# A change to a kernel

A Trainium2 kernel in Tile. Each change is traced through the code before it is run; then its result is given, and at the end why.

## The inputs

From the reference program:

~~~python
D_MODEL = 1024
BATCH = 1
SEQ = 512
DEPTH = 1
GM_GROUPS = 4
GM_DIM = 128
GM_WIDTH = GM_GROUPS * GM_DIM
GM_CHUNK = 128
GDN_HEADS = 4
GDN_DK = 128
GDN_DV = 128
GDN_QK_WIDTH = GDN_HEADS * GDN_DK
GDN_V_WIDTH = GDN_HEADS * GDN_DV
GDN_CONV = 4
GDN_CHUNK = 64
D_MIX = GM_WIDTH + GDN_V_WIDTH
IN_SPLITS = (GM_WIDTH, 2 * GM_WIDTH, 2 * GM_WIDTH + GDN_QK_WIDTH, 2 * GM_WIDTH + 2 * GDN_QK_WIDTH, 2 * GM_WIDTH + 2 * GDN_QK_WIDTH + GDN_V_WIDTH, 2 * GM_WIDTH + 2 * GDN_QK_WIDTH + 2 * GDN_V_WIDTH, 2 * GM_WIDTH + 2 * GDN_QK_WIDTH + 2 * GDN_V_WIDTH + GDN_HEADS)
IN_COLS = IN_SPLITS[-1] + GDN_HEADS
N_EXPERTS = 32
TOP_K = 4
D_FF = D_MODEL
SWIGLU_LIMIT = 7.0
SWIGLU_ALPHA = 1.702
MOE_BLOCK = 256
N_MOD = 6
EPS = 1e-6
kernel_name = 'hybrid_gmlp_gdn_moe_adaln'
_drawn_inputs = setup_inputs
def setup_inputs(seed: int = 0) -> dict:
    key = jax.random.key(seed)
    ks = jax.random.split(key, 24)
    L, D = DEPTH, D_MODEL
    def nrm(k, shape, s):
        return s * jax.random.normal(k, shape, jnp.float32)
    return {
        'x': nrm(ks[0], (BATCH, SEQ, D), 1.0),
        'c': nrm(ks[1], (BATCH, D), 1.0),
        'w_ada': nrm(ks[2], (L, D, N_MOD * D), 0.5 * D ** -0.5),
        'b_ada': nrm(ks[3], (L, N_MOD * D), 0.02),
        'norm1_w': 1.0 + nrm(ks[4], (L, D), 0.05),
        'w_in': nrm(ks[5], (L, D, IN_COLS), D ** -0.5),
        'gm_vnorm_w': 1.0 + nrm(ks[6], (L, GM_GROUPS, GM_DIM), 0.05),
        'gm_w_spatial': nrm(ks[7], (L, GM_GROUPS, GM_CHUNK, GM_CHUNK), GM_CHUNK ** -0.5),
        'gm_b_spatial': 1.0 + nrm(ks[8], (L, GM_GROUPS, GM_CHUNK), 0.1),
        'gdn_conv_w': nrm(ks[9], (L, GDN_CONV, 2 * GDN_QK_WIDTH + GDN_V_WIDTH), GDN_CONV ** -0.5),
        'gdn_a_log': jnp.log(jax.random.uniform(ks[10], (L, GDN_HEADS), jnp.float32, 1.0, 16.0)),
        'gdn_dt_bias': jnp.log(jnp.expm1(jax.random.uniform(ks[11], (L, GDN_HEADS), jnp.float32, 1e-3, 1e-1))),
        'gdn_onorm_w': 1.0 + nrm(ks[12], (L, GDN_DV), 0.05),
        'w_out': nrm(ks[13], (L, D_MIX, D), D_MIX ** -0.5),
        'norm2_w': 1.0 + nrm(ks[14], (L, D), 0.05),
        'w_router': nrm(ks[15], (L, D, N_EXPERTS), D ** -0.5),
        'b_router': nrm(ks[16], (L, N_EXPERTS), 0.01),
        'w_gu': nrm(ks[17], (L, N_EXPERTS, D, 2 * D_FF), D ** -0.5),
        'b_gu': nrm(ks[18], (L, N_EXPERTS, 2 * D_FF), 0.02),
        'w_down': nrm(ks[19], (L, N_EXPERTS, D_FF, D), D_FF ** -0.5),
        'b_down': nrm(ks[20], (L, N_EXPERTS, D), 0.02),
        'norm_f_w': 1.0 + nrm(ks[21], (D,), 0.05),
    }
def setup_inputs(seed=0):
    import zlib
    import numpy as np
    out = dict(_drawn_inputs(seed))
    spreads = {}
    factors = {'norm1_w': 2.702,
     'gm_vnorm_w': 6.891,
     'gm_b_spatial': 2.859,
     'gdn_dt_bias': 3.218,
     'gdn_onorm_w': 5.553,
     'b_router': 36.959,
     'b_gu': 47.136,
     'b_down': 56.497,
     'norm2_w': 6.921}
    for name, (base, spread) in spreads.items():
        noise = np.random.default_rng([zlib.crc32(name.encode()), seed]).standard_normal(out[name].shape)
        drawn = base * np.exp(spread * noise) if base else spread * noise
        out[name] = jnp.asarray(drawn.astype(out[name].dtype))
    for name, factor in factors.items():
        out[name] = (out[name] * factor).astype(out[name].dtype)
    return out
~~~

## The kernel

This version passes the check below. Parts that the changes do not touch are left out, as marked.

~~~python
from contextlib import ExitStack
import concourse.bass as bass
import concourse.tile as tile
from concourse import mybir
F32 = mybir.dt.float32
F32R = mybir.dt.float32r
BF16 = mybir.dt.bfloat16
I32 = mybir.dt.int32
U32 = mybir.dt.uint32
AF = mybir.ActivationFunctionType
OP = mybir.AluOpType
AX = mybir.AxisListType
PSUM = bass.MemoryType.PSUM
DRAM = bass.MemoryType.DRAM
P = 128
SEQ = 512
D = 1024
KC = D // P
NT = SEQ // P
NE = 32
TOPK = 4
EPS = 1e-6
NEG = -1e30
COL_U, COL_GV, COL_Q, COL_K, COL_V, COL_Z, COL_AB = 0, 512, 1024, 1536, 2048, 2560, 3072
N_CHUNK = 8
CH = 64
CAP = 512
UNIT = 64
N_RING = 13
N_W = 4
N_STAGE = 2
N_MS = 3
N_EARLY = 8
SPLIT_BUFS = 3
POOL_EVERY = 1000
def row_bcast(src, offset, n, parts=P):
    return bass.AP(tensor=src.tensor, offset=src.offset + offset, ap=[[0, parts], [1, n]])
def hybrid_block(tc, x, c, w_ada, b_ada, norm1_w, w_in, gm_vnorm_w, gm_w_spatial, gm_b_spatial,
# ... lines 39 to 41 left out
    V, S, G, T = nc.vector, nc.scalar, nc.gpsimd, nc.tensor
    top = ExitStack()
    const = top.enter_context(tc.tile_pool(name="const", bufs=1, side="left"))
    r0 = top.enter_context(tc.tile_pool(name="r0", bufs=1, side="left"))
    ry = ExitStack()
    yp = ry.enter_context(tc.tile_pool(name="yp", bufs=1, side="right"))
    pps = ExitStack()
    psB = pps.enter_context(tc.tile_pool(name="psB", bufs=8, space=PSUM))
    def show(name, t):
        if dbg is not None and name in dbg:
            nc.gpsimd.dma_start(dbg[name], t)
    def mm(o, l, r, start=True, stop=True):
        T.matmul(o, l, r, start=start, stop=stop, skip_group_check=True)
    def bank(shape=None):
        return psB.tile(shape or [P, 512], F32, name="bank", tag="bank")
    def rsqrt(dst, src, pool):
        shp = [P, src.free_size()]
        a = pool.tile(shp, F32, name=f"rs{shp[1]}", bufs=2)
        y = pool.tile(shp, F32, name=f"ry{shp[1]}", bufs=2)
        V.tensor_scalar(a.bitcast(I32), src.bitcast(I32), 1, None, op0=OP.logical_shift_right)
        V.tensor_scalar(y.bitcast(I32), a.bitcast(I32), -1.0, 1597463007.0, op0=OP.mult, op1=OP.add)
        for i in range(3):
            V.scalar_tensor_tensor(a, y, -0.5, y, op0=OP.mult, op1=OP.mult)
            V.tensor_tensor(a, a, src, op=OP.mult)
            V.scalar_tensor_tensor(dst if i == 2 else y, a, 1.5, y, op0=OP.add, op1=OP.mult)
    pro = ExitStack()
    pp = pro.enter_context(tc.tile_pool(name="pro", bufs=1, side="right", reuse_waits="tile"))
    pre = ExitStack()
    pq = pre.enter_context(tc.tile_pool(name="pre", bufs=1, side="right"))
    vt = pq.tile([125, P], F32, name="vt")
# ... lines 72 to 78 left out
    xts = [pq.tile([P, D], F32, name=f"x{t}") for t in range(NT)]
# ... lines 80 to 82 left out
    def load_ada1(half):
        for k in range(KC):
            w = pq.tile([P, 2, 512], F32, name="ada1", bufs=12)
            nc.sync.dma_start(w, w_ada[0, k * P:(k + 1) * P, 0:2048].rearrange(
                "p (s h c) -> p s h c", s=2, h=2)[:, :, half, :])
            ada1[half, k] = w
    load_ada1(0)
    jp = pp.tile([P, P], I32, name="jp")
    G.iota(jp, pattern=[[1, P]], base=0, channel_multiplier=-1)
    ident = const.tile([P, P], F32, name="ident")
    V.tensor_scalar(ident, jp, 0.0, None, op0=OP.is_equal)
    ones = pp.tile([P, P], F32, name="ones")
# ... lines 95 to 98 left out
    cols = const.tile([P, 125], F32, name="cols")
    V.tensor_copy(cols, cols_ps)
    c_act = const.tile([P, KC], F32, name="c_act")
    S.activation(c_act, cols[:, 0:8], AF.Silu)
    n1c, n2c, onc, bac = cols[:, 8:16], cols[:, 16:24], cols[:, 72:73], cols[:, 73:121]
    def convc(j, blk):
        return cols[:, 24 + j * 12 + blk:25 + j * 12 + blk]
    def load_half(src, i, mul=None):
        nk = src.shape[0] // P // 2
        w = pp.tile([P, 1024], F32, name="w", bufs=N_STAGE)
        w3 = w.rearrange("p (k c) -> p k c", k=nk)
        nc.sync.dma_start(w3, src[i * nk * P:(i + 1) * nk * P, :].rearrange("(k p) c -> p k c", p=P))
        if mul is not None:
            G.tensor_tensor(w3, w3, mul, op=OP.mult)
        hi = pp.tile([P, 1024], F32R, name="whi", bufs=N_W)
        lo = pp.tile([P, 1024], F32R, name="wlo", bufs=N_W)
        S.activation(hi, w, AF.Copy)
        G.tensor_tensor(lo, w, hi.bitcast(F32), op=OP.subtract)
        return hi.rearrange("p (k c) -> p k c", k=nk), lo.rearrange("p (k c) -> p k c", k=nk)
    def w_cols(c0):
        return w_in[0, :, c0:c0 + 256]
    def w_mix(part, f):
        return w_out[0, part * 512:(part + 1) * 512, f * 512:(f + 1) * 512]
# ... lines 122 to 128 left out
    def ahead(n):
        while len(ready) < min(n_used[0] + n, len(order)):
            src, i = order[len(ready)]
            f = len(ready) - n_in
            g1f = (f // 2) % 2
            ready.append(load_half(src, i, g1row[:, None, g1f * 512:(g1f + 1) * 512].to_broadcast([P, 2, 512])
                                   if f >= 0 else None))
    def take():
        ahead(3)
        n_used[0] += 1
        return ready[n_used[0] - 1]
    def proj_half(ps, w, i, j):
        hi, lo = w
        js = slice(j * P, (j + 1) * P)
        n = 0
        for a, b in ((hi, hhi), (lo, hhi), (hi, hlo)):
            for k in range(4):
                mm(ps, a[:, k, js], b[:, i * 4 + k, :], start=i == 0 and n == 0, stop=i == 1 and n == 11)
                n += 1
    hT = r0.tile([P, KC, SEQ], F32, name="hT", tag="f16")
    ss = pq.tile([P, NT], F32, name="ss")
    sq = pq.tile([P, D], F32, name="sq")
# ... lines 151 to 163 left out
    sel2 = const.tile([P, 2], F32, name="sel2")
    V.tensor_tensor(sel2[:, 0:1], ident[:, 0:1], ident[:, 32:33], op=OP.add)
    V.tensor_tensor(sel2[:, 1:2], ident[:, 64:65], ident[:, 96:97], op=OP.add)
    g1row = pp.tile([P, D], F32, name="g1row")
    g2f = r0.tile([P, D], F32, name="g2f")
    sh1 = const.tile([P, KC], F32, name="sh1")
    s1 = const.tile([P, KC], F32, name="s1")
    hhi = yp.tile([P, KC, SEQ], F32R, name="hhi", tag="hi16")
    hlo = yp.tile([P, KC, SEQ], F32R, name="hlo", tag="lo16")
    def modulate(half):
# ... lines 174 to 179 left out
        mrs = pq.tile([P, 512], F32, name="mrs")
# ... lines 181 to 206 left out
    gd = gds.enter_context(tc.tile_pool(name="gd", bufs=1, side="right", reuse_waits="tile"))
    ivs = ExitStack()
    iv = ivs.enter_context(tc.tile_pool(name="iv", bufs=1, side="right", reuse_waits="tile"))
    jp64 = gd.tile([P, CH], I32, name="jp64")
    V.tensor_copy(jp64[0:64, :], jp[0:64, 0:64])
    V.tensor_copy(jp64[64:128, :], jp[64:128, 64:128])
    tri64 = gd.tile([P, CH], F32, name="tri64")
    V.tensor_scalar(tri64, jp64, 0.0, None, op0=OP.is_ge)
    strict64 = gd.tile([P, CH], F32, name="strict64")
    V.tensor_scalar(strict64, jp64, 0.0, None, op0=OP.is_gt)
    id64 = gd.tile([P, CH], F32, name="id64")
    V.tensor_scalar(id64, jp64, 0.0, None, op0=OP.is_equal)
    mneg = gd.tile([P, CH], BF16, name="mneg")
    V.tensor_scalar(mneg, jp64, 0.0, NEG, op0=OP.is_lt, op1=OP.mult)
    ident_b = gd.tile([P, P], BF16, name="ident_b")
    V.tensor_copy(ident_b, ident)
    bd1 = gd.tile([P, P], F32, name="bd1")
# ... lines 224 to 226 left out
    tribd = gd.tile([P, P], F32, name="tribd")
    V.scalar_tensor_tensor(tribd, jp, 0.0, bd1, op0=OP.is_ge, op1=OP.mult)
    ii = gd.tile([P, 32], I32, name="ii")
    G.iota(ii, pattern=[[1, 32]], base=0, channel_multiplier=0)
    pi = gd.tile([P, 32], I32, name="pi")
    G.iota(pi, pattern=[[0, 32]], base=0, channel_multiplier=1)
    id32 = gd.tile([P, 32], F32, name="id32")
    lvl = gd.tile([P, 5, 32], F32, name="lvl")
    ta = gd.tile([P, 3, 32], I32, name="ta")
    V.tensor_scalar(ta[:, 2, :], pi, 31, None, op0=OP.bitwise_and)
    V.tensor_tensor(id32, ta[:, 2, :], ii, op=OP.is_equal)
    for n in range(5):
# ... lines 239 to 241 left out
        tb = gd.tile([P, 2, 32], F32, name="tb")
# ... lines 243 to 247 left out
    qm = gd.tile([P, 2], F32, name="qm")
# ... lines 249 to 252 left out
    def conv_silu(ps, blk, dst):
        t = gd.tile([P, SEQ], F32, name="cv", tag="cv", bufs=3)
        S.activation(t, ps, AF.Copy, scale=convc(3, blk))
        for j in (2, 1, 0):
            d = 3 - j
            V.scalar_tensor_tensor(t[:, d:SEQ], ps[:, 0:SEQ - d], convc(j, blk), t[:, d:SEQ],
                                   op0=OP.mult, op1=OP.add)
        S.activation(dst, t.rearrange("p (c i) -> p c i", i=CH), AF.Silu)
    def bc_col(a, n):
        return a[:, :, None].to_broadcast([P, a.shape[1], n])
    wab = gd.tile([P, KC, 8], F32, name="wab")
    S.dma_start(wab, w_in[0, :, COL_AB:COL_AB + 8].rearrange("(k p) c -> p k c", p=P))
    wab2 = gd.tile([P, KC, 16], F32R, name="wab2")
    S.activation(wab2[:, :, 0:8], wab, AF.Copy)
    V.tensor_tensor(wab2[:, :, 8:16], wab, wab2[:, :, 0:8].bitcast(F32), op=OP.subtract)
    alog = gd.tile([P, 2], F32, name="alog")
    dtb = gd.tile([P, 2], F32, name="dtb")
# ... lines 270 to 273 left out
    gcol = gd.tile([P, N_CHUNK, 2], F32, name="gcol")
    eg = gd.tile([P, N_CHUNK, 2], F32, name="eg")
    ed = gd.tile([P, N_CHUNK, 2], F32, name="ed")
    egl = gd.tile([P, 2, N_CHUNK, 2], F32, name="egl")
    ga = gd.tile([P, N_CHUNK, 2], F32, name="ga")
    beta = gd.tile([P, N_CHUNK, 2], F32, name="beta")
    gaf = ga.rearrange("p c h -> p (c h)")
    edf = ed.rearrange("p c h -> p (c h)")
    def gates():
        si = gd.tile([16, 2, 2, 2], I32, name="si")
        G.iota(si, pattern=[[1, 2], [4, 2], [2, 2]], base=0, channel_multiplier=0)
        sp = gd.tile([16, 8], I32, name="sp")
        G.iota(sp, pattern=[[0, 8]], base=0, channel_multiplier=1)
        V.tensor_scalar(sp, sp, 7, None, op0=OP.bitwise_and)
        sab = gd.tile([16, 2, 4], F32, name="sab")
# ... lines 289 to 294 left out
        abT = gd.tile([16, SEQ], F32, name="abT", tag="cv", bufs=3)
        V.tensor_copy(abT, ab_ps)
        yield
        abh = bank([P, N_CHUNK, 2, 2])
        for ch in range(N_CHUNK):
# ... lines 300 to 303 left out
        sm = gd.tile([P, 8, 16], F32, name="sm")
        def tmp(i):
            return sm[:, i, :].rearrange("p (c h) -> p c h", h=2)
# ... lines 307 to 319 left out
        nega = gd.tile([P, 2], F32, name="nega")
# ... lines 321 to 327 left out
        show("beta", beta)
        yield
        gp = bank([P, 4, 16])
        mm(gp[:, 0, :], tribd, gaf)
# ... lines 332 to 340 left out
    wsl = gd.tile([P, 4, P], F32, name="wsl", tag="cv", bufs=3)
    S.dma_start(wsl, gm_w_spatial[0].rearrange("g t s -> t g s"))
    wsT = gd.tile([P, 4, P], F32, name="wsT")
    trif = gd.tile([P, P], F32, name="trif")
    V.tensor_scalar(trif, jp, 0.0, None, op0=OP.is_ge)
    bsp = gd.tile([P, 4, P], F32, name="bsp")
    S.dma_start(bsp.rearrange("p a b -> p (a b)"), row_bcast(gm_b_spatial, 0, 512))
    sh2 = const.tile([P, KC], F32, name="sh2")
    s2 = const.tile([P, KC], F32, name="s2")
    S.dma_start(g1row, row_bcast(b_ada, 2 * D, D))
    S.dma_start(g2f, row_bcast(b_ada, 5 * D, D))
    adaw = r0.tile([P, 4, D], F32, name="adaw", tag="f16")
    def ada_rest():
# ... lines 354 to 356 left out
        def load():
            if steps and free:
                part, k = steps.pop(0)
                b = free.pop(0)
                nc.sync.dma_start(adaw[:, b, :], w_ada[0, k * P:(k + 1) * P, part * D:(part + 1) * D])
                buf[part, k] = b
        for part in range(2, 6):
            if part in (3,):
                mrow = bank()
                for k in range(0, KC, 2):
                    while free and steps:
                        load()
                    for q in range(2):
# ... lines 370 to 374 left out
                        free.append(buf[part, k + q])
                    yield
                mrs = gd.tile([P, 512], F32, name="mrs2", tag="cv", bufs=3)
                S.activation(mrs, mrow, AF.Copy)
# ... lines 379 to 383 left out
                if part == 4:
                    V.scalar_tensor_tensor(s2, s2, 1.0, n2c, op0=OP.add, op1=OP.mult)
                yield
                continue
            for k in range(KC):
                while free and steps:
                    load()
                b = buf[part, k]
                w = adaw[:, b, :]
                if k == 0:
                    acc, ab_ = w, b
                    S.activation(acc, acc, AF.Copy, scale=c_act[:, 0:1])
                else:
                    if k in (2,5):
                        S.activation(w, w, AF.Copy, scale=c_act[:, k:k + 1])
                        G.tensor_tensor(acc, acc, w, op=OP.add)
                    else:
                        V.scalar_tensor_tensor(acc, w, c_act[:, k:k + 1], acc, op0=OP.mult, op1=OP.add)
                    free.append(b)
                yield
            if part == 2:
                for half in range(2):
                    fs = slice(half * 512, (half + 1) * 512)
                    ps = bank()
                    mm(ps, ones, acc[:, fs])
                    V.tensor_tensor(g1row[:, fs], g1row[:, fs], ps, op=OP.add)
            elif part == 5:
                for half in range(2):
                    fs = slice(half * 512, (half + 1) * 512)
                    ps = bank()
                    mm(ps, ones, acc[:, fs])
                    V.tensor_tensor(g2f[:, fs], g2f[:, fs], ps, op=OP.add)
            else:
                ps = bank([P, KC])
                for i in range(KC):
                    mm(ps[:, i:i + 1], acc[:, i * P:(i + 1) * P], one_col)
                dst = sh2 if part == 3 else s2
                V.tensor_tensor(dst, ps, bac[:, part * 8:part * 8 + 8], op=OP.add)
                if part == 4:
                    V.scalar_tensor_tensor(s2, s2, 1.0, n2c, op0=OP.add, op1=OP.mult)
            free.append(ab_)
            yield
    background = ada_rest()
    def rep(m, n):
        return m[:, None, :].to_broadcast([P, n, m.shape[1]])
    kT = gd.tile([P, N_CHUNK, 2, 2, CH], F32, name="kT", tag="kz")
    qT = gd.tile([P, N_CHUNK, 2, 2, CH], F32, name="qT")
    vT = gd.tile([P, N_CHUNK, 2, 2, CH], F32, name="vT", tag="vo")
    def proj(use):
        ps = [bank() for _ in range(2)]
        for i in range(2):
            w = take()
            for j in range(2):
                proj_half(ps[j], w, i, j)
                if i:
                    late.append(lambda j=j: use(j, ps[j]))
                yield
    def conv_to(dst, hp, base):
        return lambda hb, ps: conv_silu(ps, base + hp * 2 + hb, dst[:, :, hp, hb, :])
    def first_fill():
        yield from proj(conv_to(qT, 1, 0))
        for hp in range(2):
            yield from proj(conv_to(vT, hp, 8))
    fill_from = [first_fill()]
    late = []
    n_back = 2
    def fill(n):
        for i in range(n):
            if fill_from:
                done = late[:]
                late.clear()
                if next(fill_from[0], fill_from) is fill_from:
                    fill_from.pop(0)
                for f in done:
                    f()
            for _ in range(n_back):
                next(background, None)
    man = tc.manual_schedule(engines={mybir.EngineType.SP})
    man.__enter__()
    gate_steps = gates()
    next(gate_steps)
    for f in range(3):
        w = take()
        for hb in range(2):
            proj_half(fps[f * 2 + hb], w, 1, hb)
            for g in late:
                g()
            late.clear()
            use = conv_to(*((kT, f, 4) if f < 2 else (qT, 0, 0)))
            late.append(lambda use=use, hb=hb, ps=fps[f * 2 + hb]: use(hb, ps))
            next(background, None)
            if f == 0 and hb == 0:
                next(gate_steps)
    next(gate_steps, None)
    fill(1)
    pw = bank([P, 4, P])
    for g in range(4):
        T.transpose(pw[:, g, :], wsl[:, g, :], ident)
    V.tensor_tensor(wsT, pw, rep(trif, 4), op=OP.mult)
    NC2 = N_CHUNK * 2
    gcf, egf = gcol.rearrange("p c h -> p (c h)"), eg.rearrange("p c h -> p (c h)")
    bef = beta.rearrange("p c h -> p (c h)")
    gt = iv.tile([P, NC2, CH], F32, name="gt", tag="gt")
    dec = gd.tile([P, NC2, CH], F32, name="dec")
    decs = iv.tile([P, NC2, CH], F32, name="decs", tag="xf")
    V.tensor_tensor(gt, bc_col(gaf, CH), rep(tri64, NC2), op=OP.mult)
    for g in range(2):
        gs = slice(g * 8, g * 8 + 8)
        gr = bank([P, 8, CH])
        mm(gr, ident_b, rep(mneg, 8), start=True, stop=False)
        mm(gr, bd1, gt[:, gs, :], start=False, stop=True)
        V.tensor_tensor(dec[:, gs, :], gr, bc_col(gcf[:, gs], CH), op=OP.subtract)
        S.activation(dec[:, gs, :], dec[:, gs, :], AF.Exp)
        G.tensor_tensor(decs[:, gs, :], dec[:, gs, :], rep(strict64, 8), op=OP.mult)
    ssk = gd.tile([P, 2, NC2], F32, name="ssk")
    nrm = gd.tile([P, 7, NC2], F32, name="nrm")
    rk, rq, rki, b2, brk, kd, bkd = (nrm[:, i, :] for i in range(7))
    mt = iv.tile([P, NC2, CH], F32, name="mt", tag="mt")
    scr = iv.tile([P, NC2, CH], F32, name="scr", tag="gt")
    for g in range(2):
        gs = slice(g * 8, g * 8 + 8)
        kk = bank([P, 8, CH])
        for c8 in range(8):
            ch, hp = divmod(g * 8 + c8, 2)
            for hb in range(2):
                mm(kk[hb * 64:hb * 64 + 64, c8, :], kT[:, ch, hp, hb, :], kT[:, ch, hp, hb, :])
        V.tensor_tensor(scr[:, gs, :], kk, rep(id64, 8), op=OP.mult)
        V.tensor_tensor(mt[:, gs, :], kk, decs[:, gs, :], op=OP.mult)
    V.tensor_reduce(ssk[:, 0, :], scr, axis=AX.X, op=OP.add)
    V.tensor_scalar(ssk[:, 0, :], ssk[:, 0, :], EPS, None, op0=OP.add)
    fill(1)
    rsqrt(rk, ssk[:, 0, :], gd)
    V.tensor_tensor(brk, bef, rk, op=OP.mult)
    V.tensor_tensor(b2, brk, rk, op=OP.mult)
    V.tensor_tensor(mt, mt, bc_col(b2, CH), op=OP.mult)
    V.tensor_tensor(rki, ssk[:, 0, :], rk, op=OP.mult)
    V.tensor_tensor(kd, edf, rk, op=OP.mult)
    V.tensor_tensor(bkd, brk, kd, op=OP.mult)
    fill(1)
    md = iv.tile([P, NC2, 32], F32, name="md")
    xtd = iv.tile([P, NC2, 32], F32, name="xtd")
    xd = iv.tile([P, NC2, 32], F32, name="xd")
    w1 = iv.tile([P, NC2, 32], F32, name="w1")
# ... lines 527 to 531 left out
    for n in range(4):
        ms.append(iv.tile([P, NC2, 32], F32, name="ms", bufs=N_MS))
        G.tensor_tensor(ms[n], md, rep(lvl[:, n + 1, :], NC2), op=OP.mult)
    def turn(gs):
        V.transpose(xd[:, gs, :].rearrange("p c i -> p (c i)"), xtd[:, gs, :].rearrange("p c i -> p (c i)"))
# ... lines 537 to 577 left out
    xf = iv.tile([P, NC2, CH], F32, name="xf", tag="xf")
# ... lines 579 to 584 left out
    xfe = iv.tile([P, NC2, CH], F32, name="xfe", tag="gt")
    xfv = gd.tile([P, NC2, CH], F32, name="xfv")
    V.tensor_tensor(xfe, xf, bc_col(egf, CH), op=OP.mult)
    V.tensor_tensor(xfv, xf, bc_col(rki, CH), op=OP.mult)
    while fill_from:
        fill(1)
    qkt = gd.tile([P, NC2, CH], F32, name="qkt")
    scr = iv.tile([P, NC2, CH], F32, name="scr2", tag="mt")
# ... lines 593 to 607 left out
    ktk = gd.tile([P, NC2, P], F32, name="ktk")
    vtk = gd.tile([P, NC2, P], F32, name="vtk")
# ... lines 610 to 616 left out
    nz = gd.tile([P, 2, NC2, CH], F32, name="nz", tag="kz")
# ... lines 618 to 625 left out
    xp = top.enter_context(tc.tile_pool(name="xp", bufs=1, side="left", reuse_waits="tile"))
    x2 = [xp.tile([P, D], F32, name=f"x2_{t}", tag=f"x2_{t}") for t in range(NT)]
    for t in range(NT):
        S.dma_start(x2[t], x[0, t * P:(t + 1) * P, :])
    b3 = xp.tile([96, 3 * D], BF16, name="b3")
    sel_i = gd.tile([96, 96], BF16, name="sel_i")
    V.tensor_copy(sel_i, ident[0:96, 0:96])
    sel = xp.tile([96, NE], BF16, name="sel")
    V.tensor_tensor(sel, sel_i[:, 0:32], sel_i[:, 32:64], op=OP.add)
    V.tensor_tensor(sel, sel, sel_i[:, 64:96], op=OP.add)
    def bias_parts():
        for q in range(6):
            src = b_down[0, :, (q - 4) * 512:(q - 3) * 512] if q > 3 else b_gu[0, :, q * 512:(q + 1) * 512]
            bf = gd.tile([96, 512], F32, name="bf", tag="cv", bufs=3)
            bo = b3[:, q * 512:(q + 1) * 512]
            for r in range(3):
                S.dma_start(bf[r * 32:r * 32 + 32, :], src)
            yield
            V.tensor_copy(bo, bf)
            V.tensor_tensor(bf[0:64], bf[0:64], bo[0:64], op=OP.subtract)
            V.tensor_copy(bo[0:64], bf[0:64])
            yield
            V.tensor_tensor(bf[0:32], bf[0:32], bo[0:32], op=OP.subtract)
            V.tensor_copy(bo[0:32], bf[0:32])
            yield
    for _ in background:
        pass
    yy = r0.tile([P, KC, SEQ], F32, name="yy", tag="f16")
    ya, yb = yy[:, 0:4], yy[:, 4:8]
    yhi = yp.tile([P, KC, SEQ], F32R, name="yhi", tag="hi16")
    ylo = yp.tile([P, KC, SEQ], F32R, name="ylo", tag="lo16")
    def split_y(k):
        S.activation(yhi[:, k, :], yy[:, k, :], AF.Copy)
        V.tensor_tensor(ylo[:, k, :], yy[:, k, :], yhi[:, k, :].bitcast(F32), op=OP.subtract)
    def split_yt(t):
        ts = slice(t * P, (t + 1) * P)
        S.activation(yhi[:, 4:8, ts], yb[:, :, ts], AF.Copy)
        V.tensor_tensor(ylo[:, 4:8, ts], yb[:, :, ts], yhi[:, 4:8, ts].bitcast(F32), op=OP.subtract)
    def gelu_times(half):
        def use(j, ps):
            k = half * 2 + j
            u = gd.tile([P, SEQ], F32, name="gu", tag="cv", bufs=3)
            S.activation(u, ps, AF.Gelu)
            V.tensor_tensor(ya[:, k, :], ya[:, k, :], u, op=OP.mult)
            split_y(k)
        return use
    def silu_to(half):
        return lambda j, ps: S.activation(yb[:, half * 2 + j, :], ps, AF.Silu)
    def gate_value(half, then):
        pgs = [bank([P, 2, 256]) for _ in range(2)]
        for i in range(2):
            hi, lo = take()
            for t in range(NT):
                n = 0
                for a, b in ((hhi, hi), (hhi, lo), (hlo, hi)):
                    for k in range(4):
                        mm(pgs[t // 2][:, t % 2, :], a[:, i * 4 + k, t * P:(t + 1) * P], b[:, k, :],
                           start=i == 0 and n == 0 and t % 2 == 0, stop=i == 1 and n == 11)
                        n += 1
                if t % 2:
                    yield
        def norm():
            for tp in range(2):
                gv = gd.tile([P, 2, 2, P], F32, name="gv", bufs=2)
                S.activation(gv.rearrange("p t a b -> p t (a b)"), pgs[tp], AF.Gelu)
                gsq = gd.tile([P, 4, P], F32, name="gsq")
                gss = gd.tile([P, 4], F32, name="gss", bufs=2)
                gvf = gv.rearrange("p t a b -> p (t a) b")
                V.tensor_tensor(gsq, gvf, gvf, op=OP.mult)
                V.tensor_reduce(gss, gsq, axis=AX.X, op=OP.add)
                V.tensor_scalar(gss, gss, 1.0 / P, EPS, op0=OP.mult, op1=OP.add)
                rsqrt(gss, gss, gd)
                V.tensor_tensor(gvf, gvf, bc_col(gss, P), op=OP.mult)
                then.append((half, tp * 2 * P, gv))
        late.append(norm)
    def gate_mix(half, t0, gv):
        pz = bank([P, 2, 2, P])
        for t in range(2):
            for j in range(2):
                mm(pz[:, j, t, :], gv[:, t, j, :], wsT[:, half * 2 + j, :])
        for j in range(2):
            g = half * 2 + j
            V.scalar_tensor_tensor(ya[:, g, t0:t0 + 2 * P].rearrange("p (t s) -> p t s", t=2), pz[:, j],
                                   cols[:, 121 + g:122 + g], rep(bsp[:, g, :], 2), op0=OP.mult, op1=OP.add)
    def out_mm(part, w, f, t):
        ts, fs = slice(t * P, (t + 1) * P), slice(f * 512, f * 512 + 512)
        ps = bank()
        n = 0
        for i, (hi, lo) in enumerate(w):
            for a, b in ((yhi, hi), (ylo, hi), (yhi, lo)):
                for k in range(2):
                    mm(ps, a[:, part * 4 + i * 2 + k, ts], b[:, k, :], start=n == 0, stop=n == 11)
                    n += 1
        return lambda: V.tensor_tensor(x2[t][:, fs], x2[t][:, fs], ps, op=OP.add)
    def second_fill():
        for half in range(2):
            yield from proj(silu_to(half))
        then = []
        yield from gate_value(0, then)
        for steps in (gate_value(1, then), proj(gelu_times(0))):
            n = 0
            for _ in steps:
                yield
                n += 1
                if n in (2, 3):
                    gate_mix(*then.pop(0))
        yield from proj(gelu_times(1))
        yield
        for f in range(2):
            w = [take(), take()]
            for t in range(NT):
                late.append(out_mm(0, w, f, t))
                yield
    fill_from.append(second_fill())
    background = bias_parts()
    n_back = 1
    st = gd.tile([P, 2, 2, P], F32, name="st")
    oo = gd.tile([P, NC2, P], F32, name="oo", tag="vo")
    sso = gd.tile([P, NC2], F32, name="sso")
    rows = [slice(0, 64), slice(64, 128)]
    pairs = [(hb, hp) for hb in range(2) for hp in range(2)]
    on = gd.tile([P, 2, NC2], F32, name="on")
    V.tensor_scalar(on[:, 0, :], rq, float(P) ** -0.5, None, op0=OP.mult)
    V.tensor_tensor(on[:, 1, :], on[:, 0, :], on[:, 0, :], op=OP.mult)
    def out_norm(t):
        gs = slice(t * 4, t * 4 + 4)
        on0, on1 = on[:, 0, gs], on[:, 1, gs]
        V.tensor_tensor(on1, on1, sso[:, gs], op=OP.mult)
        V.tensor_scalar(on1, on1, 1.0 / P, EPS, op0=OP.mult, op1=OP.add)
        rsqrt(on1, on1, gd)
        V.tensor_tensor(on0, on0, on1, op=OP.mult)
        V.tensor_tensor(oo[:, gs, :], oo[:, gs, :], bc_col(on0, P), op=OP.mult)
        def turn():
            pt = bank([P, 2, 4, CH])
            for c4 in range(4):
                T.transpose(pt.rearrange("p a b i -> p (a b i)")[:, c4 * P:(c4 + 1) * P], oo[:, t * 4 + c4, :], ident)
            for c in range(2):
                t0 = (t * 2 + c) * CH
                V.scalar_tensor_tensor(yb[:, :, t0:t0 + CH], pt[:, c], onc, yb[:, :, t0:t0 + CH],
                                       op0=OP.mult, op1=OP.mult)
        return turn
    for ch in range(N_CHUNK):
        c2 = slice(ch * 2, ch * 2 + 2)
        pv = bank([P, 2, P])
        po = bank([P, 2, 2, P])
        vk = gd.tile([P, 2, P], F32, name="vk", bufs=2)
        vn = gd.tile([P, 2, P], F32, name="vn", bufs=2)
        for hb, hp in pairs:
            mm(pv[rows[hb], hp, :], xfv[rows[hb], ch * 2 + hp, :], vtk[rows[hb], ch * 2 + hp, :],
               start=hp == 0, stop=ch == 0)
        if ch:
            for hb, hp in pairs:
                mm(pv[rows[hb], hp, :], nz[:, hb, ch * 2 + hp, :], st[:, hb, hp, :], start=False, stop=True)
        V.tensor_tensor(vk, pv, bc_col(bkd[:, c2], P), op=OP.mult)
        fill(1)
        if ch:
            for hb, hp in pairs:
                mm(po[rows[hb], 0, hp, :], qT[:, ch, hp, hb, :], st[:, hb, hp, :])
        V.tensor_tensor(vn, pv, bc_col(brk[:, c2], P), op=OP.mult)
        if ch < N_CHUNK - 1:
            for hb in range(2):
                ps = bank([P, 2, P])
                for hp in range(2):
                    mm(ps[:, hp, :], ktk[rows[hb], ch * 2 + hp, :], vk[rows[hb], hp, :])
                if ch:
                    for hp in range(2):
                        V.scalar_tensor_tensor(st[:, hb, hp, :], st[:, hb, hp, :], egl[:, hb, ch, hp:hp + 1],
                                               ps[:, hp, :], op0=OP.mult, op1=OP.add)
                else:
                    V.tensor_copy(st[:, hb], ps)
        fill(2)
# ... lines 797 to 804 left out
        for hp in range(2):
            osq = gd.tile([P, P], F32, name="osq", bufs=2)
            S.activation(osq, oo[:, ch * 2 + hp, :], AF.Square, accum_out=sso[:, ch * 2 + hp:ch * 2 + hp + 1])
        fill(1)
        if ch % 2:
            turn_o = out_norm(ch // 2)
            if ch < N_CHUNK - 1:
                late.append(turn_o)
        if ch == N_CHUNK - 2:
            split_yt(0)
            split_yt(1)
    while fill_from:
        fill(1)
    for f in late:
        f()
    for _ in background:
# ... lines 821 to 830 left out
    xhi = r0.tile([P, NT, D], F32R, name="xhi", tag="f16")
    xlo = [None] * NT
    inv = xp.tile([P, NT], F32, name="inv")
    posm = xp.tile([P, NT, NE], F32, name="posm")
    wts = xp.tile([P, NT, TOPK], F32, name="wts")
    slots = xp.tile([P, NT, TOPK], I32, name="slots")
    cnt = xp.tile([1, NE], I32, name="cnt")
    offs = xp.tile([1, NE], I32, name="offs")
    cls = xp.tile([1, NE], I32, name="cls")
    clsf = xp.tile([1, NE], F32, name="clsf")
    cntf = xp.tile([NE, NE], F32, name="cntf")
    strict32 = xp.tile([NE, NE], F32, name="strict32")
    eids = xp.tile([1, NE], I32, name="eids")
    ixf = xp.tile([P, NT, TOPK], F32, name="ixf")
    moe = ExitStack()
    moe_sb = ExitStack()
    wpa = moe_sb.enter_context(tc.tile_pool(name="wpa", bufs=1, side="left", reuse_waits="tile"))
    ring = [wpa.tile([P, 2048], F32, name=f"ring{i}") for i in range(N_EARLY)]
    ids = {0: 0}
    def load_chunk(i):
        p, j = divmod(i, 12)
        if p >= n_exp:
            return
        t = ring[i % N_RING]
        e = bass.ds(ids[p], 1) if p else slice(0, 1)
        if j < KC:
            nc.sync.dma_start(t, w_gu[0, e, j * P:(j + 1) * P, :].rearrange("e p c -> (e p) c"))
        else:
            j -= KC
            nc.sync.dma_start(t.rearrange("p (k c) -> p k c", k=2),
                              w_down[0, e, j * 256:(j + 1) * 256, :].rearrange("e (k p) c -> p (e k) c", p=P))
    op = ExitStack()
    ow = op.enter_context(tc.tile_pool(name="ow", bufs=1, side="left", reuse_waits="tile"))
    iota_i = ow.tile([P, P], I32, name="iota_i")
    G.iota(iota_i, pattern=[[1, P]], base=0, channel_multiplier=0)
    iota = xp.tile([P, P], F32, name="iota")
    V.tensor_copy(iota, iota_i)
    iota32 = iota[:, 0:NE]
    strict_b = ow.tile([P, P], BF16, name="strict_b")
    V.tensor_scalar(strict_b, jp, 0.0, None, op0=OP.is_gt)
    V.tensor_scalar(strict32, jp[0:NE, 0:NE], 0.0, None, op0=OP.is_gt)
    ones_b = ow.tile([P, P], BF16, name="ones_b")
    V.memset(ones_b, 1.0)
    mb = ow.tile([P, NT, NE], BF16, name="mb")
    wr = ow.tile([P, KC, NE], F32, name="wr")
    S.dma_start(wr, w_router[0].rearrange("(k p) e -> p k e", p=P))
    wr2 = ow.tile([P, KC, NE], F32, name="wr2")
    V.tensor_tensor(wr2, wr, s2[:, :, None].to_broadcast([P, KC, NE]), op=OP.mult)
    lb = ow.tile([P, NE], F32, name="lb")
# ... lines 880 to 887 left out
    def norm2(t):
        xt = ow.tile([P, D], F32, name="xt", bufs=2)
        ss = ow.tile([P, 2], F32, name="ss2", bufs=2)
        S.activation(xt, x2[t], AF.Square, accum_out=ss[:, 0:1])
        V.tensor_scalar(ss[:, 0:1], ss[:, 0:1], 1.0 / D, EPS, op0=OP.mult, op1=OP.add)
        rsqrt(ss[:, 1:2], ss[:, 0:1], ow)
        V.tensor_scalar(xt, x2[t], ss[:, 1:2], None, op0=OP.mult)
        V.tensor_tensor(inv[:, t:t + 1], ss[:, 0:1], ss[:, 1:2], op=OP.mult)
        xns.append(xt)
    def parts(t):
        S.activation(xhi[:, t, :], xns[t], AF.Copy)
        xlo[t] = xp.tile([P, D], F32R, name=f"xlo{t}", tag=f"x2_{t}")
        G.tensor_tensor(xlo[t], xns[t], xhi[:, t, :].bitcast(F32), op=OP.subtract)
    def logits(t):
        xnT = ow.tile([P, KC, P], F32, name="xnT", bufs=2)
# ... lines 903 to 911 left out
        lg = ow.tile([P, NE], F32, name="lg", bufs=2)
# ... lines 913 to 915 left out
        mx = ow.tile([P, 8], F32, name="mx", bufs=4)
        ix = ow.tile([P, 8], U32, name="ix", bufs=2)
# ... lines 918 to 920 left out
        m = ow.tile([P, NE], F32, name="m", bufs=4)
# ... lines 922 to 926 left out
    def places(t, m):
        for u in range(t):
            mm(pos_ps[:, t, :], ones_b, mb[:, u, :], start=u == 0, stop=False)
        mm(pos_ps[:, t, :], strict_b, mb[:, t, :], start=t == 0, stop=True)
        V.scalar_tensor_tensor(posm[:, t, :], pos_ps[:, t, :], 1.0, m, op0=OP.add, op1=OP.mult)
        V.tensor_scalar(posm[:, t, :], posm[:, t, :], -1.0, None, op0=OP.add)
    def weights(t, mx):
        nm = ow.tile([P, 8], F32, name="nm", bufs=2)
        V.tensor_scalar(nm[:, 0:1], mx[:, 0:1], -1.0, None, op0=OP.mult)
        S.activation(nm[:, 4:8], mx[:, 0:4], AF.Exp, bias=nm[:, 0:1], accum_out=nm[:, 1:2])
        V.reciprocal(nm[:, 2:3], nm[:, 1:2])
        V.tensor_scalar(wts[:, t, :], nm[:, 4:8], nm[:, 2:3], None, op0=OP.mult)
# ... lines 939 to 941 left out
    def route(t):
        routed.append(logits(t))
        parts(t)
        if t:
            places(t - 1, routed[t - 1][1])
    for t in range(NT):
# ... lines 948 to 951 left out
        if t == NT - 1:
            pro.close()
            ry.close()
            wpb = moe_sb.enter_context(tc.tile_pool(name="wpb", bufs=1, side="right", reuse_waits="tile"))
            ring += [wpb.tile([P, 2048], F32, name=f"ring{i}") for i in range(N_EARLY, N_RING)]
# ... lines 957 to 974 left out
    if dbg is not None and "x2" in dbg:
        for t in range(NT):
            xd_ = ow.tile([P, D], F32, name="xd_")
# ... lines 978 to 987 left out
    mp = moe_sb.enter_context(tc.tile_pool(name="mp", bufs=2, side="right", reuse_waits="tile"))
    psT2 = moe.enter_context(tc.tile_pool(name="psT2", bufs=2, space=PSUM))
    psG = moe.enter_context(tc.tile_pool(name="psG", bufs=6, space=PSUM))
    dp = moe.enter_context(tc.tile_pool(name="dp", bufs=1, space=DRAM))
    n_rows = SEQ * TOPK
    y_rows = dp.tile([n_rows + CAP, D], F32, name="y_rows")
    def row_slice(row, n):
        return slice(row, row + n) if isinstance(row, int) else bass.ds(row, n)
    def gather(pcol, n, h):
        pm = mp.tile([P, NT, P], F32R, name="pm", tag="ati", bufs=1)[:, :, 0:n]
        for t in range(NT):
            V.tensor_scalar(pm[:, t, :], iota[:, 0:n], pcol[:, t:t + 1], None, op0=OP.is_equal)
        xg = mp.tile([P, 2, 512], F32, name="xg", tag="sg", bufs=1)[0:n]
        for b in range(2):
            gp_ = psT2.tile([P, 512], F32, name="t")[0:n]
# ... lines 1003 to 1006 left out
        def finish(b):
            tp = psT2.tile([P, 4, P], F32, name="t")[:, :, 0:n]
            for j in range(4):
                T.transpose(tp[:, j], xg[:, b, j * P:(j + 1) * P], ident[0:n, 0:n])
            cs = slice(b * 4, b * 4 + 4)
            V.tensor_tensor(h[:, cs], tp, s2[:, cs, None].to_broadcast([P, 4, n]), op=OP.mult)
            V.tensor_tensor(h[:, cs], h[:, cs], sh2[:, cs, None].to_broadcast([P, 4, n]), op=OP.add)
        return finish
    n_split = [0]
    def split_w(w):
        hi = mp.tile([P, 512], F32R, name="whi", bufs=SPLIT_BUFS)
        lo = mp.tile([P, 512], F32R, name="wlo", bufs=SPLIT_BUFS)
        S.activation(hi, w, AF.Copy)
        n_split[0] += 1
        (V if n_split[0] % POOL_EVERY else G).tensor_tensor(lo, w, hi.bitcast(F32), op=OP.subtract)
        return hi, lo
    def swiglu(sums, w, small=False):
        n = sums[0][0].shape[0]
        g, u, sg = ((mp.tile([P, 256], F32, name=nm + "x", bufs=1) if small else
                     mp.tile([P, D], F32, name=nm, bufs=1))[0:n] for nm in ("gate", "up", "sg"))
        for i, (gate, up) in enumerate(sums):
            g_, u_, s_ = (a[:, i * w:i * w + w] for a in (g, u, sg))
            V.tensor_scalar(g_, gate, 7.0, None, op0=OP.min)
            S.activation(s_, g_, AF.Sigmoid, scale=1.702)
            V.tensor_scalar(u_, up, 7.0, -7.0, op0=OP.min, op1=OP.max)
            V.tensor_tensor(g_, g_, s_, op=OP.mult)
            V.scalar_tensor_tensor(u_, u_, 1.0, g_, op0=OP.add, op1=OP.mult)
        return u
    class Unit:
        def __init__(self, e, n, first, h, row):
            self.e, self.n, self.h, self.first = e, n, h, first
            self.small = first > 0 and n == 32
            self.row = row + first if first else row
            self.ng, self.w = P // n, D * n // P
            self.lsel = sel[:, e:e + 1].to_broadcast([96, n])
        def gu_start(self):
            n, w = self.n, self.w
            ps = [psG.tile([P, 512], F32, name="gu") for _ in range(2 if n == 64 else 1)]
            if n == 64:
                self.gate, self.up = ps[0], ps[1]
            else:
                self.gate, self.up = ps[0][:, 0:w], ps[0][:, w:2 * w]
            self.both = None if n == 64 else ps[0].rearrange("p (i c) -> p i c", i=2)
            self.gu_mm(self.lsel, b3[:, 0:2 * D], True, False)
        def gu_mm(self, l, src, start, stop):
            n, w = self.n, self.w
            if self.both is not None:
                v = src.rearrange("p (i c) -> p i c", i=2)
                for b in range(self.ng):
                    mm(self.both[b * n:b * n + n], l, v[:, :, b * w:b * w + w], start=start, stop=stop)
                return
            for i, o in ((0, self.gate), (1, self.up)):
                for b in range(self.ng):
                    mm(o[b * n:b * n + n, :], l, src[:, i * D + b * w:i * D + b * w + w], start=start, stop=stop)
        def gu_chunk(self, k, wt):
            self.gu_mm(self.h[:, k, :], wt, False, k == KC - 1)
        def act(self):
            self.a = swiglu([(self.gate, self.up)], self.w, self.small)
        def turn(self):
            nj = self.w // P
            t = psG.tile([P, 4, P], F32, name="gu")[:, 0:nj]
            for j in range(nj):
                T.transpose(t[:, j, :], self.a[:, j * P:(j + 1) * P], ident)
            self.at = mp.tile([P, 4, P], F32, name="at", tag="hx", bufs=1)[:, 0:nj]
            S.activation(self.at, t, AF.Copy)
        def down_mm(self, l, src, start, stop):
            n, w = self.n, self.w
            for b in range(self.ng):
                mm(self.dn[b * n:b * n + n, :], l, src[:, b * w:b * w + w], start=start, stop=stop)
        def down_start(self):
            self.dn = psG.tile([P, 512], F32, name="gu")[:, 0:self.w]
            self.down_mm(self.lsel, b3[:, 2 * D:3 * D], True, False)
        def down_chunk(self, f, src):
            n, nj = self.n, self.w // P
            b, j = divmod(f, nj)
            self.down_mm(self.at[:, j, b * n:b * n + n], src, False, f == KC - 1)
        def store(self):
            yo = (mp.tile([P, 256], F32, name="yx", tag="sgx", bufs=1) if self.small else
                  mp.tile([P, D], F32, name="yo", bufs=1))[:, 0:self.w]
            for b in range(self.ng):
                bs = slice(b * self.n, b * self.n + self.n)
                V.tensor_tensor(yo[bs], self.dn[bs], g2f[bs, b * self.w:b * self.w + self.w], op=OP.mult)
            nc.sync.dma_start(y_rows[row_slice(self.row, self.n), :].rearrange("s (b d) -> b s d", b=self.ng), yo)
    class Wide:
        small = False
        def __init__(self, e, n, h, row):
            self.e, self.n, self.h, self.row = e, n, h, row
            self.lsel = sel[:, e:e + 1].to_broadcast([96, n])
        def gu_start(self):
            self.gu = [psG.tile([P, 512], F32, name="gu")[0:self.n] for _ in range(4)]
            for c in range(4):
                mm(self.gu[c], self.lsel, b3[:, c * 512:(c + 1) * 512], True, False)
        def gu_chunk(self, k, wt):
            hh, hl = self.h[k]
            for c in range(4):
                hi, lo = split_w(wt[:, c * 512:(c + 1) * 512])
                for a, b in ((hh, hi), (hl, hi), (hh, lo)):
                    mm(self.gu[c], a, b, False, k == KC - 1 and b is lo)
        def act(self):
            self.a = swiglu([(self.gu[c], self.gu[2 + c]) for c in range(2)], 512)
        def turn(self):
            n = self.n
            self.at = mp.tile([P, KC, P], F32R, name="ati", bufs=1)[:, :, 0:n]
            self.al = mp.tile([P, KC, P], F32R, name="atl", bufs=1)[:, :, 0:n]
            for c in range(2):
                t = psG.tile([P, 4, P], F32, name="gu")[:, :, 0:n]
                for j in range(4):
                    T.transpose(t[:, j, :], self.a[:, (c * 4 + j) * P:(c * 4 + j + 1) * P], ident[0:n, 0:n])
                cs = slice(c * 4, c * 4 + 4)
                S.activation(self.at[:, cs, :], t, AF.Copy)
                V.tensor_tensor(self.al[:, cs, :], t, self.at[:, cs, :].bitcast(F32), op=OP.subtract)
        def down_start(self):
            self.dn = [psG.tile([P, 512], F32, name="gu")[0:self.n] for _ in range(2)]
            for c in range(2):
                mm(self.dn[c], self.lsel, b3[:, 2 * D + c * 512:2 * D + (c + 1) * 512], True, False)
        def down_chunk(self, f, src):
            for c in range(2):
                hi, lo = split_w(src[:, c * 512:(c + 1) * 512])
                for a, b in ((self.at, hi), (self.al, hi), (self.at, lo)):
                    mm(self.dn[c], a[:, f, :], b, False, f == KC - 1 and b is lo)
        def store(self):
            yo = mp.tile([P, D], F32, name="yo", bufs=1)[0:self.n]
            for c in range(2):
                cs = slice(c * 512, (c + 1) * 512)
                V.tensor_tensor(yo[:, cs], self.dn[c], g2f[0:self.n, cs], op=OP.mult)
            nc.sync.dma_start(y_rows[row_slice(self.row, self.n), :], yo)
    E_ = mybir.EngineType
    engines = [E_.PE, E_.Activation, E_.DVE, E_.SP, E_.Pool]
    h_next = mp.tile([P, KC, P], F32, name="hn", bufs=1)
    h_hi = mp.tile([P, KC, P], F32R, name="hhi", bufs=1)
    h_lo = mp.tile([P, KC, P], F32R, name="hlo", bufs=1)
    def shifted(e, first):
        pc = mp.tile([P, NT], F32, name="pc")
        V.tensor_scalar(pc, posm[:, :, e], float(-first), None, op0=OP.add)
        return pc
# ... lines 1142 to 1178 left out
    def gather_into(e):
        if e >= n_exp:
            return None
        return gather(posm[:, :, e], P, h_next)
    def split_h(e):
        if e >= n_exp:
            return
        for c in range(2):
            cs = slice(c * 4, c * 4 + 4)
            S.activation(h_hi[:, cs], h_next[:, cs], AF.Copy)
            V.tensor_tensor(h_lo[:, cs], h_next[:, cs], h_hi[:, cs].bitcast(F32), op=OP.subtract)
    def more(e, n, first):
        h = mp.tile([P, KC, 64], F32, name="hx", bufs=1)[:, :, 0:n]
        finish = gather(shifted(e, first), n, h)
        for b in range(2):
            finish(b)
        return Unit(e, n, first, h, rows[e])
    oz = mp.tile([NE, 170], F32, name="oz", bufs=1)
# ... lines 1197 to 1214 left out
    def order_rows():
        o = psT2.tile([P, 512], F32, name="t")
# ... lines 1217 to 1230 left out
    def order_slots():
        pt = psT2.tile([P, 4, P], F32, name="t")[0:NE]
        for t in range(NT):
            T.transpose(pt[:, t, :], posm[:, t, :], ident)
        post = mp.tile([P, 4, P], F32, name="post", tag="sg", bufs=1)[0:NE]
        S.activation(post, pt, AF.Copy)
        o = psT2.tile([P, 512], F32, name="t")
# ... lines 1238 to 1243 left out
        o2 = psT2.tile([P, 512], F32, name="t")
# ... lines 1245 to 1252 left out
    sf = mp.tile([P, NT, TOPK], F32, name="sf", bufs=1)
    junk = mp.tile([P, NE], F32, name="junk", bufs=1)
    rows, kinds = {0: 0}, {}
    def load_id(p):
        if p >= n_exp:
            return
        ids[p] = nc.values_load(eids[0:1, p:p + 1], engines=[E_.SP], min_val=0, max_val=NE - 1,
                                skip_runtime_bounds_check_because="a permutation of the experts")
    def load_kind(p):
        if p >= n_exp:
            return
        kinds[p] = nc.values_load(cls[0:1, p:p + 1], engines=engines, min_val=0, max_val=5,
                                  skip_runtime_bounds_check_because="five comparisons summed")
    def load_row(p):
        if p >= n_exp:
            return
        rows[p] = nc.values_load(offs[0:1, p:p + 1], engines=[E_.SP], min_val=0, max_val=n_rows,
                                 skip_runtime_bounds_check_because="sums of counts that sum to 2048")
# ... lines 1271 to 1280 left out
    def after_act(e):
        if e == 0:
            order_slots()
        return gather_into(e + 1)
# ... lines 1285 to 1308 left out
    fp = top.enter_context(tc.tile_pool(name="fp", bufs=2, side="right"))
    nf = fp.tile([P, D], F32, name="nf", bufs=1)
    S.dma_start(nf, row_bcast(norm_f_w, 0, D))
    for t in range(NT):
        a = fp.tile([P, D], F32, name="xa")
        V.tensor_tensor(a, xhi[:, t, :].bitcast(F32), xlo[t].bitcast(F32), op=OP.add)
        V.tensor_scalar(a, a, inv[:, t:t + 1], None, op0=OP.mult)
        for k in range(TOPK):
            yt = fp.tile([P, D], F32, name="yt", bufs=4)
# ... lines 1318 to 1320 left out
        ss = fp.tile([P, 1], F32, name="ssf")
        sq = fp.tile([P, D], F32, name="sqf", bufs=1)
# ... lines 1323 to 1329 left out
_INS = ['x', 'c', 'w_ada', 'b_ada', 'norm1_w', 'w_in', 'gm_vnorm_w', 'gm_w_spatial', 'gm_b_spatial',
        'gdn_conv_w', 'gdn_a_log', 'gdn_dt_bias', 'gdn_onorm_w', 'w_out', 'norm2_w', 'w_router',
        'b_router', 'w_gu', 'b_gu', 'w_down', 'b_down', 'norm_f_w']
_OUTS = [((1, 512, 1024), 'float32')]
def kernel(**inputs):
# ... lines 1335 to 1339 left out
    for name in _INS:
        a = _np.ascontiguousarray(inputs[name])
        arrays[f"in_{name}_dram"] = a
        args.append(nc.dram_tensor(f"in_{name}_dram", a.shape, mybir.dt.from_np(a.dtype),
                                   kind="ExternalInput").ap())
    for i, (shape, dtype) in enumerate(_OUTS):
        args.append(nc.dram_tensor(f"out_{i}_dram", shape, mybir.dt.from_np(_np.dtype(dtype)),
# ... lines 1347 to 1352 left out
~~~

## The check

Each version is built for the chip and then run in the instruction-level simulator with its race detector on. The run must end, and the outputs must be finite and agree with the reference within bounds. A version can fail by a data race, a semaphore race, a deadlock, NaN or inf, wrong values, a read of memory that it has not written, or a refusal by the build. The simulator fills memory that was never written with NaN and refuses most reads of bytes that still belong to an earlier tile. Tile gives a tile its slot at its first write; tiles of one tag take their slots in the order in which the code first writes them, while other ready work may be reordered; a deadlock over slots is found when the kernel is built.

## Change 1, to the kernel above

~~~diff
--- before.py
+++ after.py
@@ -445,17 +445,19 @@
         for hp in range(2):
             yield from proj(conv_to(vT, hp, 8))
     fill_from = [first_fill()]
-    late = []
+    late, due = [], []
     n_back = 2
+    def flush():
+        while due:
+            due.pop(0)()
     def fill(n):
         for i in range(n):
             if fill_from:
-                done = late[:]
+                due.extend(late)
                 late.clear()
                 if next(fill_from[0], fill_from) is fill_from:
                     fill_from.pop(0)
-                for f in done:
-                    f()
+                flush()
             for _ in range(n_back):
                 next(background, None)
     man = tc.manual_schedule(engines={mybir.EngineType.SP})
@@ -730,7 +732,7 @@
                 if n in (2, 3):
                     gate_mix(*then.pop(0))
         yield from proj(gelu_times(1))
-        yield
+        flush()
         for f in range(2):
             w = [take(), take()]
             for t in range(NT):
~~~

### Trace

1. Hunk 1 adds the list `due` and the function `flush`, which pops from the front. `fill` now moves `late` into `due`, steps the generator, then flushes. Hunk 2 replaces the bare `yield` after `proj(gelu_times(1))` with `flush()`. No tile, shape, tag or semaphore is named. The order of emission is affected around the "bank" tag (8 banks), "cv" (3 slots), `ya`, `yhi`, `ylo`, and the `take()` weights.

2. Does the new `fill` differ before the new `flush()` is reached? The old `done = late[:]` was taken before `next`, and its callbacks ran after `next`. The new `due.extend(late)`, `late.clear()`, `next`, `flush()` run the same callbacks in the same order. Anything the generator appends during `next` goes to `late`, not `due`. `first_fill` never calls `flush`, and the startup loop drains `late` itself. Every `fill` leaves `due` empty, so no callback runs twice.

3. Steps of `second_fill`, from printed yields: two `proj(silu_to)` take 1 to 8 and `gate_value(0)` takes 9 to 12. `gate_value(1)` takes 13 to 16, `proj(gelu_times(0))` 17 to 20, and `proj(gelu_times(1))` 21 to 24. Step 23 appends the use for k=2. Step 24 runs it after appending the use for k=3.

4. Does `out_mm(0, w, 0, 0)` read `yhi[:, 3]` before its write is emitted? At step 25 `due` first receives the k=3 use. The generator resumes after `proj`, and `flush()` emits Gelu into `u`, the multiply into `ya[:, 3, :]`, then `split_y(3)`. Only afterwards are `take()` twice and `out_mm` reached, reading `a[:, part * 4 + i * 2 + k, ts]`, indices 0 to 3. The uses for k=0, 1, 2 ran at steps 20, 21 and 24. The replaced `yield` served exactly this ordering, and `flush()` keeps it.

5. Are `ya` inputs complete by then? `gate_mix` for half 0 falls in steps 15 and 16, and for half 1 in steps 19 and 20. Each `norm` runs at steps 14 and 18, so `then.pop(0)` finds entries. This closes.

6. Could `flush()` run a `turn_o` too early? With four printed fills per chunk, step 25 is the first fill of ch=6, and `due` is the k=3 use followed by `turn_o` for t=2. Its `oo` block was scaled by `out_norm(2)` in ch=5, and its `yb` columns came from the silu uses at steps 4, 5, 8 and 9. For t=0, `turn_o` joins `late` behind the step 8 silu use, so FIFO puts silu first. Left-out lines 797 to 804 may add fills; the order inside step 25 does not depend on that count.

7. `yhi` shares the one-slot tag "hi16" with `hhi`. `split_y(0)` is emitted at step 20 while `hhi` reads continue through step 24. The tile waits for its slot on all `hhi` readers. All of those are emitted before step 25, and `split_y(3)` keeps its place behind them, so no new cycle arises. "lo16" is the same.

8. Banks: at step 25 the gelu bank is read by `flush()` before the new `out_mm` bank is written. Any `turn_o` bank is also read inside its callback. Each `out_mm` bank is live for one further step, next to `pv`, `po` and up to two state banks: at most about six. The preceding proj phase held two accumulating banks plus a deferred one.

9. Weights: `N_W = 4`. The two takes for f=0 bring indices a to a+3. The takes for f=1 reach a+4 and a+5, whose slots belonged to a and a+1. `out_mm` emits its matmuls immediately and defers only the add, so those readers are already emitted. SP's manual order sees the same sequence of loads. "cv" also holds one `bf` across three background steps and a short-lived `u`, within three slots.

10. The end: the generator has one step fewer, with `out_mm` at 25 to 32 and exhaustion at 33. `next` returns the default, `pop(0)` follows, and `flush()` emits the last `x2` add. A `turn_o` appended after exhaustion stays in `late` for `for f in late`. `split_yt(0)` and `split_yt(1)` at ch=6 need the turns from ch=1 and ch=3, already run. The bias parts are drained by `for _ in background`. Lines 821 to 830 are left out, but they receive empty `late` and `due` apart from callbacks that have run.

11. No fault was found. The riskiest access is the first `out_mm` reading `yhi`/`ylo` row 3 in the same step; `flush()` standing before `w = [take(), take()]` closes it. The forecast is a pass, with slight residual risk from schedule shifts in unseen lines.

Verdict before the run: it passes the check (chance of passing: 94 in 100).

### Result

The version passed the check.

## Why change 1 passed

A near version read memory that it had not written, or went out of bounds:

~~~text
RuntimeError: Attempt to read data for sbuf tensor yhi_1991 (id: 181) accessed memory that's potentially conflicting with
  - hhi_197 (line 171, 
~~~

From that version to this one:

~~~diff
--- before.py
+++ after.py
@@ -446,20 +446,17 @@
             yield from proj(conv_to(vT, hp, 8))
     fill_from = [first_fill()]
-    late = []
+    late, due = [], []
     n_back = 2
     def flush():
-        done = late[:]
-        late.clear()
-        for f in done:
-            f()
+        while due:
+            due.pop(0)()
     def fill(n):
         for i in range(n):
             if fill_from:
-                done = late[:]
+                due.extend(late)
                 late.clear()
                 if next(fill_from[0], fill_from) is fill_from:
                     fill_from.pop(0)
-                for f in done:
-                    f()
+                flush()
             for _ in range(n_back):
                 next(background, None)
~~~

At the fill after the last `proj(gelu_times(1))` step, the k=3 callback is still pending. It was appended during the previous step, and only it calls `split_y(3)`. The removed `yield` let it run before the generator reached `out_mm`, which reads `yhi` and `ylo` rows 0 to 3.

Now `fill` moves it with `due.extend(late)` before calling `next`, and the generator's own `flush()` pops it from `due` ahead of `w = [take(), take()]` and the first `out_mm`. The row is therefore written before it is read.

In the near version `fill` had already taken the callback into the local `done` and cleared `late`. Its `flush()` copied the empty `late` and did nothing, so `out_mm` was emitted before `split_y(3)`. The message fits: a read of `yhi_1991` met bytes last held by `hhi_197`, which shares tag "hi16". That the read is row 3 in the first `out_mm` is likely, since the message does not name the instruction.

The deciding rule comes from the code and the message: a deferred writer must be emitted before its reader, and a flush must reach the list that holds it. No skill page is needed.

On a chip. No chip run of this version is shown, and a pass in the simulator leaves that open.

The trace in hindsight. The forecast was right. Steps 3 and 4 decided it: step 24 appends the k=3 use, and at step 25 `due` holds it when the generator's `flush()` runs. Recounts agree: 24 yields before the first `out_mm`, eight `out_mm` at 25 to 32, exhaustion at 33, and four printed fills per chunk. Step 9's a+4 and a+5 rest on the left-out `order`; the fill-to-chunk mapping in steps 6 and 10 rests on no fills in the left-out lines 797 to 804. The pass settles, for the simulator, the doubts about banks, weight slots and the shared "hi16" tag.

To carry over. When a pipeline step is replaced by an explicit flush of deferred callbacks, check which list holds the pending writer at that moment: a local copy already taken by the caller is out of the flush's reach. Then check that the writer is emitted before the next reader.
